# A change to a kernel

A Trainium2 kernel in raw Bass for eight cores. Each change is traced through the code before it is run; then its result is given, and at the end why.

## The inputs

From the reference program:

~~~python
D_MODEL = 2048
BATCH = 4
SEQ = 4096
DEPTH = 1
DEC_BATCH = 2
DEC_SEQ = 8192
D_MIX = D_MODEL
C_CONV = D_MIX // 2
CONV_WIDTH = 31
HEAD_DIM = 128
N_HEADS = (D_MIX - C_CONV) // HEAD_DIM
N_KV_HEADS = 2
GROUP = N_HEADS // N_KV_HEADS
WINDOW = 128
BLOCK = 128
ROPE_THETA = 10000.0
NORM_EPS = 1e-6
LN_EPS = 1e-5
D_ATTN = N_HEADS * HEAD_DIM
D_KV = N_KV_HEADS * HEAD_DIM
SPLITS = (C_CONV, C_CONV, C_CONV, D_ATTN, D_KV, D_KV, D_ATTN)
D_IN_PROJ = 3 * C_CONV + 2 * D_ATTN + 2 * D_KV
def setup_inputs(seed: int = 0) -> dict:
    key = jax.random.key(seed)
    ks = jax.random.split(key, 14)
    f32 = jnp.float32
    return {
        "x_prompt": jax.random.normal(ks[0], (BATCH, SEQ, D_MODEL), f32),
        "x_sample": jax.random.normal(ks[1], (DEC_BATCH, DEC_SEQ, D_MODEL), f32),
        "norm_g": 1.0 + 0.02 * jax.random.normal(ks[2], (DEPTH, D_MODEL), f32),
        "w_in": jax.random.normal(ks[3], (DEPTH, D_MODEL, D_IN_PROJ), f32) * D_MODEL ** -0.5,
        "w_dw": jax.random.normal(ks[4], (DEPTH, CONV_WIDTH, C_CONV), f32) * CONV_WIDTH ** -0.5,
        "b_dw": 0.02 * jax.random.normal(ks[5], (DEPTH, C_CONV), f32),
        "conv_ln_g": 1.0 + 0.02 * jax.random.normal(ks[6], (DEPTH, C_CONV), f32),
        "conv_ln_b": 0.02 * jax.random.normal(ks[7], (DEPTH, C_CONV), f32),
        "w_pw": jax.random.normal(ks[8], (DEPTH, C_CONV, C_CONV), f32) * C_CONV ** -0.5,
        "attn_sink": jax.random.normal(ks[9], (DEPTH, N_HEADS), f32),
        "w_out": jax.random.normal(ks[10], (DEPTH, D_MIX, D_MODEL), f32) * D_MIX ** -0.5,
        "final_norm_g": 1.0 + 0.02 * jax.random.normal(ks[11], (D_MODEL,), f32),
    }
~~~

## The kernel

This version passes the check below. Parts that the changes do not touch are left out, as marked.

~~~python
import math
from contextlib import ExitStack
import numpy as np
import concourse.bass as bass
import concourse.mybir as mybir
from concourse.bass_utils import run_bass_kernel_spmd
F32 = mybir.dt.float32
BF16 = mybir.dt.bfloat16
ALU = mybir.AluOpType
AF = mybir.ActivationFunctionType
NCORES = 8
D = 2048
OWN = 4096
STREAM = OWN + 256
NT = 8
NSLOT = 32
RING = 10
SCALE = 1.0 / math.sqrt(128.0)
G_N, LN_G, LN_B, SINK, B_DW = 0, 16, 24, 32, 40
NV = 40 + 256
RING_BASE, HT_BASE, CONST_BASE, ZONE = 16512, 98432, 131200, 134400
W0_ORDER = [(j, s) for j in range(NT) for s in range(10)]
FRONT = [1, 2, 3, 4, 0, 33] + list(range(5, 33))
# ... lines 24 to 33 stand in the diff
def front_home(n):
    if n < 4:
        return 0, n
    if n < 6:
        return -1, n - 4
    return (n - 6) // 4 + 1, (n - 6) % 4
def fronts_before(j):
    return 4 if j == 0 else 6 + 4 * j
LAG = 5
AHEAD = 4
STAT_STEP = 6
def stat_pairs(t):
    return {STAT_STEP: ((0, 1), (2, 3)), STAT_STEP + 1: ((4, 5), (6, 7))}.get(t, ((), ()))
LN0_FIRST = 9
TAIL_PW = {1: 68, 3: 69, 5: 70, 7: 71}
TAIL_OUT = {0: 72}
def ln0_chunk(t):
    c, odd = divmod(t - LN0_FIRST, 2)
    return c if 0 <= c < 8 and not odd else None
def unit(n):
    j, i = divmod(n, 8)
    return j, i % 4, i // 4
def rbuf(n):
    return n % 3
def tensor_order():
    o = []
    def front(n):
        o.extend([("ht", n, 0), ("ht", n, 1)])
    def attention(t, part):
        n = t - LAG
        if part == 0 and 0 <= n < 64:
            o.extend([("sc", n, hh) for hh in range(4)])
        if part == 1:
            if 2 <= n < 66:
                o.extend([("pt", n - 2, 0), ("pt", n - 2, 1)])
            if 3 <= n < 67:
                o.append(("pv", n - 3))
    def stats(j, cs):
        if 0 in cs:
            o.extend([("s1", j), ("s2", j)])
    for n in range(4):
        front(n)
    for j, s in W0_ORDER:
        if (j, s) == (0, 0):
            o.extend([("v", 0, 0), ("k", 0, 0), ("k", 0, 1)])
        elif (j, s) == (0, 1):
            o.append(("v", 0, 1))
        elif s == 0:
            o.extend([("k", j, 0), ("k", j, 1)])
        elif s == 1:
# ... lines 84 to 95 stand in the diff
    for t in range(64 + AHEAD):
        a, b = stat_pairs(t)
        if t < 64:
            o.append(("q", t))
        stats(0, a)
        attention(t, 0)
        if t >= AHEAD:
            o.append(("ag", t - AHEAD))
        stats(0, b)
        attention(t, 1)
        if t == STAT_STEP + 1:
            o.append(("release", 0))
    for oc in range(8):
        o.append(("pw", 0, oc))
        if oc in TAIL_PW:
            attention(TAIL_PW[oc], 0)
            attention(TAIL_PW[oc], 1)
    for j in range(NT):
        for f in range(16):
            o.append(("out", j, f))
            if f < 4 and j + 1 < NT:
                stats(j + 1, (2 * f, 2 * f + 1))
            if j == 0 and f in TAIL_OUT:
                attention(TAIL_OUT[f], 0)
                attention(TAIL_OUT[f], 1)
            if f == 4 and j + 1 < NT:
                o.append(("release", j + 1))
            if f == 14 and j + 1 < NT:
                o.extend([("pw", j + 1, oc) for oc in range(8)])
    return o
def bank_plan():
    bank, before, value, last, done, b, held = {}, {}, {}, {}, 0, 7, set()
    for key in tensor_order():
        if key[0] == "release":
            held.clear()
            continue
        b = (b + 1) % 8
        while b in held:
            b = (b + 1) % 8
        bank[key], before[key], last[b] = b, last.get(b), key
        if key[0] in ("s1", "s2"):
            held.add(b)
        else:
            done += 1
            value[key] = done
    return bank, before, value
def th_order():
    o = []
    for j, s in W0_ORDER:
        if s == 0:
# ... lines 146 to 155 stand in the diff
        if t < 64:
            o.append(("q", t))
        if t >= AHEAD:
            o.append(("ag", t - AHEAD))
    for j in range(1, NT):
        o.extend([("ln", j, c) for c in range(8)])
    return o
def tt_order():
    o = []
# ... lines 165 to 171 stand in the diff
    for j in range(1, NT):
        o.extend([("ln", j, c) for c in range(8)])
    return o
def ordinals(keys):
    return {k: n for n, k in enumerate(keys)}
def slot_last_fill(L):
    if L == 0:
        return ("k", NT - 1, 1)
    if L == 1:
        return ("v", NT - 1, 1)
    if L < 10:
        return ("glu", NT - 1, L - 2)
    if L < 14:
        return ("cg", NT - 1, 2 * (L - 10) + 1)
    h = (L - 14) // 2
    return ("q", 56 + 2 * h + 1) if L % 2 == 0 else ("ag", 56 + 2 * h + 1)
def build_nc():
    nc = bass.Bass("TRN2", target_bir_lowering=False)
    xs = nc.dram_tensor("xs", [STREAM, D], F32, kind="ExternalInput").ap()
    wsl = nc.dram_tensor("wsl", [NSLOT, 128, 4096], F32, kind="ExternalInput").ap()
    toep = nc.dram_tensor("toep", [8, 128, 2048], F32, kind="ExternalInput").ap()
    cvec_d = nc.dram_tensor("cvec", [128, NV], F32, kind="ExternalInput").ap()
    gfin_d = nc.dram_tensor("gfin", [128, D], F32, kind="ExternalInput").ap()
    ident_d = nc.dram_tensor("ident", [128, 128], F32, kind="ExternalInput").ap()
    masks_d = nc.dram_tensor("masks", [128, 3 * 384], F32, kind="ExternalInput").ap()
    cs_d = nc.dram_tensor("cs", [128, 2, STREAM], F32, kind="ExternalInput").ap()
    y = nc.dram_tensor("y", [OWN, D], F32, kind="ExternalOutput").ap()
    ht_d = nc.dram_tensor("ht_d", [NT, 128, 8192], BF16).ap()
    kt_d = nc.dram_tensor("kt_d", [128, 2, STREAM], BF16).ap()
    v_d = nc.dram_tensor("v_d", [128, 34, 256], BF16).ap()
    hx_d = nc.dram_tensor("hx_d", [8, 128, NT, 544], BF16).ap()
    cg_d = nc.dram_tensor("cg_d", [NT, 128, 8, 512], BF16).ap()
    hc_d = nc.dram_tensor("hc_d", [NT, 128, 8, 512], BF16).ap()
    mx_d = nc.dram_tensor("mx_d", [NT, 128, 8, 512], BF16).ap()
    bank_of, fill_before, unit_value = bank_plan()
    th_n, tt_n = ordinals(th_order()), ordinals(tt_order())
    th_keys, tt_keys = th_order(), tt_order()
    glu_n = ordinals([k for k in th_keys if k[0] in ("glu", "vgh")])
    krope_n = ordinals([k for k in tt_keys if k[0] in ("k", "kh")])
    tr_n = ordinals([(j, s - 2) for j, s in W0_ORDER if s >= 2])
    v_n = ordinals([k for k in tensor_order() if k[0] in ("v", "vh")])
    rope_n = ordinals([k for k in tt_keys if k[0] in ("k", "kh", "q")])
    r_users = {b: [n for n in range(32) if rbuf(n) == b] for b in range(3)}
    with ExitStack() as es:
        at = lambda name, off, shape, dt: nc.alloc_sbuf_tensor_at(name, shape, dt, offset=off)
        sem = lambda name: es.enter_context(nc.semaphore(name))
        ps = lambda name, shape, dt: es.enter_context(nc.psum_tensor(name, shape, dt))
        C, Z = CONST_BASE, ZONE
# ... lines 220 to 240 left out
        khst = at("khst", Z + 40960, [128, 2, 256], BF16)
        vhst = at("vhst", Z + 41984, [128, 2, 256], BF16)
        csh = at("csh", Z + 43008, [128, 2, 256], F32)
# ... lines 244 to 246 left out
        hst = at("hst", Z + 66560, [128, 8, 544], BF16)
        S = [at(f"S{i}", Z + 75264 + 8704 * i, [128, 8, 32, 17], BF16) for i in range(2)]
# ... lines 249 to 284 left out
        const_in, csh_in, gfin_in, mask_in = sem("const_in"), sem("csh_in"), sem("gfin_in"), sem("mask_in")
        xin_in = [sem(f"xin_in{i}") for i in range(4)]
        w_in_sem = [sem(f"w_in{i}") for i in range(RING)]
# ... lines 288 to 309 left out
        const_done, ms_done, ht_done, glu_done, tr_done = sem("const_done"), sem("ms_done"), sem("ht_done"), sem("glu_done"), sem("tr_done")
        rope_cos, rope_sin, krope_done, qrope_done = sem("rope_cos"), sem("rope_sin"), sem("krope_done"), sem("qrope_done")
# ... lines 312 to 317 left out
        fsq_done, xn_done, glu_tanh, swap_done, v_done = sem("fsq_done"), sem("xn_done"), sem("glu_tanh"), sem("swap_done"), sem("v_done")
# ... lines 319 to 321 left out
        mhalf_set, pow_done, fin_pow, tail_done = sem("mhalf_set"), sem("pow_done"), sem("fin_pow"), sem("tail_done")
        tb_zero, tb_done = sem("tb_zero"), sem("tb_done")
        def emptied(key):
# ... lines 325 to 327 left out
            if kind in ("k", "kh", "q"):
                return rope_cos, rope_n[key] + 1
            if kind in ("v", "vh"):
# ... lines 331 to 333 left out
            if kind == "vgh":
# ... lines 335 to 352 left out
        def t_user(key):
            kind, a = key[0], key[1:]
            if kind in ("k", "kh"):
                return krope_done, krope_n[key] + 1
            if kind in ("glu", "vgh"):
# ... lines 358 to 367 left out
        def x_home(n):
            if n < 4:
                return xin4[n], xin_in[n], 16
            return xin[n % 2], xin_in[n % 2], 16 * (n // 2)
# ... lines 372 to 376 left out
        def _(e):
# ... lines 378 to 385 left out
            def load_cs0(j):
                if j < NT:
                    if j >= 2:
                        e.wait_ge(krope_done, krope_n[("k", j - 2, 1)] + 1)
# ... lines 390 to 406 left out
            def load_hx(c):
                if c >= 8:
                    return
                if c < 2:
# ... lines 411 to 413 left out
                    e.wait_ge(krope_done, len(krope_n))
# ... lines 415 to 460 left out
                    e.wait_ge(pe_unit, unit_value[("sc", 63, 3)])
                else:
                    e.wait_ge(pe_unit, unit_value[("out", j - 2, 15)])
                e.dma_start(out=mixC[j % 2][:, :, :], in_=cg_d[j, :, :, :]).then_inc(mixc_in[j % 2], 16)
            def load_mixm(j):
                if j >= NT:
                    return
                if j == 0:
                    e.wait_ge(pe_unit, unit_value[("ag", 63)])
                elif j == 1:
                    e.wait_ge(ogate_done, 64)
                else:
                    e.wait_ge(pe_unit, unit_value[("out", j - 2, 15)])
                e.wait_ge(mix_out[0], 16 * (j + 1))
                e.wait_ge(mix_out[1], 16 * (j + 1))
                e.dma_start(out=mixM[j % 2][:, :, :], in_=mx_d[j, :, :, :]).then_inc(mixm_in[j % 2], 16)
            def load_r(n):
                if n >= 32:
                    return
                b = rbuf(n)
                i = r_users[b].index(n)
                if i > 0:
                    e.wait_ge(y_out[b], 16 * i)
                elif b == 0:
                    e.wait_ge(pe_unit, unit_value[("sc", 55, 3)])
                elif b == 1:
                    e.wait_ge(ogate_done, 56)
                else:
                    e.wait_ge(pnorm_done, 256)
                    e.wait_ge(pe_unit, unit_value[("pt", 63, 1)])
                e.dma_start(out=r[b][:, :], in_=xs[128 + 128 * n:256 + 128 * n, :]).then_inc(r_in[b], 16)
            def store_y(n):
                b = rbuf(n)
                e.wait_ge(fin_done, n + 1)
                e.dma_start(out=y[128 * n:128 * n + 128, :], in_=r[b][:, :]).then_inc(y_out[b], 16)
            load_x(0)
            e.dma_start(out=identf[:, 0:128], in_=ident_d).then_inc(const_in, 16)
            e.dma_start(out=cv[:, :], in_=cvec_d).then_inc(const_in, 16)
            load_x(1)
# ... lines 500 to 507 stand in the diff
            e.dma_start(out=csh[:, :, 128:256], in_=cs_d[:, :, STREAM - 128:STREAM]).then_inc(csh_in, 16)
            for j, s in W0_ORDER:
                for n in next_fronts(j, s):
                    load_x(n + 2)
                if (j, s) == (0, 7):
                    load_cs0(1)
                    store_ht(0)
                if s == 0:
                    e.wait_ge(krope_done, krope_n[("k", j, 1)] + 1)
                    e.dma_start(out=kt_d[:, :, 128 + 512 * j:640 + 512 * j], in_=kst[j % 2][:, :, :]).then_inc(k_out[j % 2], 16)
                    load_cs0(j + 2)
                elif s == 1:
                    e.wait_ge(v_done, v_n[("v", j, 1)] + 1)
                    e.dma_start(out=v_d[:, 1 + 4 * j:5 + 4 * j, :], in_=vst[j % 2][:, :, :]).then_inc(v_out[j % 2], 16)
                else:
                    c = s - 2
                    if j > 0:
                        e.wait_ge(tr_done, tr_n[(j, c)] + 1)
                        store_s(j - 1, c)
                    if j == NT - 1:
                        store_s(j, c)
                        if c == 0:
# ... lines 530 to 536 stand in the diff
                    e.wait_ge(v_done, v_n[("vh",)] + 1)
                    e.dma_start(out=v_d[:, 0, :], in_=vhst[:, 0, :]).then_inc(halo_out, 16)
                    e.dma_start(out=v_d[:, 33, :], in_=vhst[:, 1, :]).then_inc(halo_out, 16)
                if fronts(j, s) and (fronts(j, s)[-1] - 5) % 4 == 0 and fronts(j, s)[-1] > 5:
                    store_ht(front_home(fronts(j, s)[-1])[0])
            def store_hc(c):
                e.wait_ge(trb_done, 4 * (c + 1))
                e.dma_start(out=hc_d[:, :, c, :].rearrange("t p x -> p t x"), in_=hcs[:, :].rearrange("p (t x) -> p t x", t=NT)).then_inc(hc_out, 16)
            for j in range(NT):
                load_ht(j + 1)
                if j == NT - 1:
                    load_cs2(0)
                    load_cs2(1)
                    e.wait_ge(halo_out, 64)
                    load_win(0)
                e.wait_ge(cgate_done, 8 * j + 4)
                e.dma_start(out=cg_d[j, :, 0:4, :], in_=cgs[:, 0:4, :]).then_inc(cg_out[0], 16)
                if j > 0:
                    store_hc(j - 1)
                e.wait_ge(cgate_done, 8 * j + 8)
                e.dma_start(out=cg_d[j, :, 4:8, :], in_=cgs[:, 4:8, :]).then_inc(cg_out[1], 16)
                load_hx(j + 2)
            store_hc(NT - 1)
            e.wait_ge(hc_out, 128)
            e.wait_ge(pe_unit, unit_value[("cg", NT - 1, 7)])
            e.dma_start(out=hcp[:, :, :], in_=hc_d[0, :, :, :]).then_inc(hcp_in, 16)
            load_win(1)
            e.wait_ge(cg_out[0], 128)
            e.wait_ge(cg_out[1], 128)
            e.dma_start(out=maskb[:, :, :].rearrange("p m k -> p (m k)"), in_=masks_d).then_inc(mask_in, 16)
            def mix_of_step(t):
                h, rest = divmod(t - LAG - 7, 4)
                if h >= 0 and rest == 0:
                    store_mix(h // 2, h % 2)
            load_ht(9)
            for t in range(64 + AHEAD):
                j, s = divmod(t, 8)
                if s == 0 and 2 <= j < NT:
                    load_win(j)
                if s == AHEAD and 1 <= j < NT - 1:
# ... lines 577 to 615 left out
        def _(e):
            def load_w(L):
                wait_slot_free(e, L)
                e.dma_start(out=wsb[L % RING][:, :], in_=wsl[L, :, :]).then_inc(w_in_sem[L % RING], 16)
            def rms_pow(n):
                if n < 4:
                    e.wait_ge(ms_done, n + 1)
                else:
                    e.wait_ge(fsq_done, n + 1 - len(DVE_SQUARES))
                    e.tensor_scalar(out=ssq[:, n % 8:n % 8 + 1], in0=ssq[:, n % 8:n % 8 + 1], scalar1=1.0 / D, scalar2=1e-6, op0=ALU.mult, op1=ALU.add).then_inc(pms_done, 1)
                    e.wait_ge(pms_done, n - 3)
                e.tensor_tensor(out=ssq[:, n % 8:n % 8 + 1], in0=ssq[:, n % 8:n % 8 + 1], in1=mhalf[:, 0:1], op=ALU.pow).then_inc(pow_done, 1)
            def load_tc(c):
                if c < 8:
                    if c >= 2:
                        e.wait_ge(tb_done, 4 * (c - 1))
                    else:
                        e.wait_ge(halo_out, 64)
                        e.wait_ge(krope_done, krope_n[("kh", 1)] + 1)
                    e.dma_start(out=Tc[c % 2][:, :, :].rearrange("p a b -> p (a b)"), in_=toep[c, :, :]).then_inc(tc_in[c % 2], 16)
            def spread(c):
                if c >= 8:
                    return
                e.wait_ge(tc_in[c % 2], 16 * (c // 2 + 1))
                if c < 2:
                    e.wait_ge(tb_zero, 2)
                    e.wait_ge(tail_done, 56)
                else:
                    e.wait_ge(pe_unit, unit_value[("cv", c - 2, 7)])
                for q in range(4):
                    e.wait_ge(tb_done, 4 * c + q)
                    e.tensor_copy(out=Tb[c % 2][32 * q:32 * q + 32, :, :, 32 * q:32 * q + 32].rearrange("p a s t -> p (a s) t"),
                                  in_=Tc[c % 2][32 * q:32 * q + 32, :, :]).then_inc(tb_done, 1)
            e.memset(mhalf[:, :], -0.5).then_inc(mhalf_set, 1)
            e.wait_ge(mhalf_set, 1)
            e.wait_ge(xin_in[0], 16)
            load_w(0)
            for n in range(4):
                rms_pow(n)
                if n == 1:
                    e.wait_ge(xin_in[3], 16)
                    load_w(1)
            load_w(2)
# ... lines 659 to 671 stand in the diff
                        load_tc(0)
                        load_tc(1)
                        for i in range(2):
                            e.memset(Tb[i][:, :, :, :].rearrange("p a s t -> p (a s t)").bitcast(F32), 0.0).then_inc(tb_zero, 1)
                    if s == 4:
                        spread(0)
                        load_tc(2)
                    if s == 6:
                        spread(1)
                        load_tc(3)
                    if s < 4:
                        load_w(RING + s)
            for j in range(NT):
                if j < 6:
                    e.wait_ge(pe_unit, unit_value[("cg", j, 0)])
                    load_w(14 + j)
                if j == NT - 1:
                    load_w(20)
                    load_w(21)
                spread(j + 2)
                load_tc(j + 4)
            e.wait_ge(hcp_out, 16)
            for L in range(22, NSLOT):
                load_w(L)
            e.wait_ge(tb_done, 32)
            for n in range(32):
                e.wait_ge(fin_ms, n + 1)
                e.tensor_tensor(out=ssq2[:, n % 4:n % 4 + 1], in0=ssq2[:, n % 4:n % 4 + 1], in1=mhalf[:, 0:1], op=ALU.pow).then_inc(fin_pow, 1)
        @block.tensor
        def _(e):
            def claim(key):
                if fill_before[key] is not None:
                    s, v = emptied(fill_before[key])
                    e.wait_ge(s, v)
                return banks[bank_of[key]]
            def weights(L):
                e.wait_ge(w_in_sem[L % RING], 16 * (L // RING + 1))
                return wsb[L % RING]
            def transpose_x(n):
                e.wait_ge(xn_done, n + 1)
                for u in range(2):
                    pb = claim(("ht", n, u))[:, :].bitcast(BF16)
                    for i in range(8):
                        ins = e.transpose(out=pb[:, i * 128:(i + 1) * 128], in_=xn[n % 2][:, (8 * u + i) * 128:(8 * u + i + 1) * 128], identity=identb[:, :])
                    ins.then_inc(pe_unit, 1)
            def project(key, wt, col, src, t0, n):
                pb = claim(key)
                w3 = wt[:, :].rearrange("p (k c) -> p k c", k=16)
# ... lines 720 to 722 left out
            def value_blocks(key, wt, src, t0):
                pb = claim(key)
                w3 = wt[:, :].rearrange("p (k c) -> p k c", k=16)
# ... lines 726 to 729 left out
            def glu_halo(c, wt):
                key = ("vgh", c)
                pb = claim(key)
                w3 = wt[:, :].rearrange("p (k c) -> p k c", k=16)
                for i in range(2):
                    for k in range(16):
                        ins = e.matmul(pb[:, 32 * i:32 * i + 32], lhsT=w3[:, k, 128 * i:128 * i + 128], rhs=hTe[:, k, 112:144], start=(k == 0), stop=(k == 15))
                ins.then_inc(pe_unit, 1)
# ... lines 738 to 787 left out
            def pointwise(j, oc):
                wt = weights(22 + oc // 4)
# ... lines 790 to 794 left out
                w8 = wt[:, :].rearrange("p (k c) -> p k c", k=8)
# ... lines 796 to 798 left out
            def output(j, f):
                blk, cg = divmod(f, 4)
                pb = claim(("out", j, f))
                if f == 0:
                    e.wait_ge(pw_done, 8 * j + 8)
                for kh in range(2):
                    if f == 0 and kh == 1:
                        e.wait_ge(mixm_in[j % 2], 16 * (j // 2 + 1))
                    w8 = weights(24 + 2 * cg + kh)[:, :].rearrange("p (k c) -> p k c", k=8)
                    for k in range(8):
                        ins = e.matmul(pb[:, :], lhsT=(mixC, mixM)[kh][j % 2][:, k, blk * 128:blk * 128 + 128], rhs=w8[:, k, :], start=(kh == 0 and k == 0), stop=(kh == 1 and k == 7))
                ins.then_inc(pe_unit, 1)
            def key_half(kc, u):
                pb = claim(("k", 0, kc)) if u == 0 else banks[bank_of[("k", 0, kc)]]
                w3 = weights(0)[:, :].rearrange("p (k c) -> p k c", k=16)
                for k in range(16):
                    ins = e.matmul(pb[:, 256 * u:256 * u + 256], lhsT=w3[:, k, 128 * kc:128 * kc + 128], rhs=hT[0][:, k, 256 * u:256 * u + 256], start=(k == 0), stop=(k == 15))
                if u == 1:
                    ins.then_inc(pe_unit, 1)
            e.wait_ge(const_done, 1)
            transpose_x(0)
            transpose_x(1)
            e.wait_ge(ht_done, 4)
            for kc in range(2):
                key_half(kc, 0)
            transpose_x(2)
            transpose_x(3)
            value_blocks(("v", 0, 0), weights(1), hT[0], 0)
            for j, s in W0_ORDER:
                wt = weights(s)
                e.wait_ge(ht_done, 2 * fronts_before(j))
                if (j, s) == (0, 0):
                    for kc in range(2):
                        key_half(kc, 1)
                elif (j, s) == (0, 1):
                    value_blocks(("v", 0, 1), wt, hT[0], 256)
                elif s == 0:
                    for kc in range(2):
                        project(("k", j, kc), wt, 128 * kc, hT[j % 2], 0, 512)
                elif s == 1:
                    for u in range(2):
                        value_blocks(("v", j, u), wt, hT[j % 2], 256 * u)
# ... lines 841 to 855 stand in the diff
                    project(("cg", j, oc), weights(10 + oc // 2), 128 * (oc % 2), hT[j % 2], 0, 512)
                    if oc == 0:
                        e.wait_ge(hx_in[j % 2], 16 * (j // 2 + 1))
                        e.wait_ge(tb_done, 4 * j + 4)
                    conv_group(j, oc)
            for t in range(64 + AHEAD):
                a, b = stat_pairs(t)
                if t < 64:
                    j, s = divmod(t, 8)
                    e.wait_ge(ht_in[j % 2], 64 + 16 * (j // 2 + 1))
                    project(("q", t), weights(14 + 2 * (s // 2)), 128 * (s % 2), hT[j % 2], 0, 512)
                statistics(0, a)
                attention(t, 0)
                if t >= AHEAD:
                    j, s = divmod(t - AHEAD, 8)
                    project(("ag", t - AHEAD), weights(15 + 2 * (s // 2)), 128 * (s % 2), hT[j % 2], 0, 512)
                statistics(0, b)
                attention(t, 1)
            for oc in range(8):
                pointwise(0, oc)
                if oc in TAIL_PW:
                    attention(TAIL_PW[oc], 0)
                    attention(TAIL_PW[oc], 1)
            for j in range(NT):
                for f in range(16):
                    output(j, f)
                    if f < 4 and j + 1 < NT:
                        statistics(j + 1, (2 * f, 2 * f + 1))
                    if j == 0 and f in TAIL_OUT:
                        attention(TAIL_OUT[f], 0)
                        attention(TAIL_OUT[f], 1)
                    if f == 14 and j + 1 < NT:
                        for oc in range(8):
                            pointwise(j + 1, oc)
        @block.scalar
        def _(e):
            def rms_square(n):
                xb, landed, v = x_home(n)
                e.wait_ge(landed, v)
                if n >= 2:
# ... lines 896 to 913 left out
            def half_tanh(key, c0, n, done):
                t = take_th(key)
                e.wait_ge(pe_unit, unit_value[key])
                e.activation(out=t[:, 0:n], in_=banks[bank_of[key]][:, c0:c0 + n], func=AF.Tanh, scale=0.5).then_inc(done, 1)
# ... lines 918 to 965 left out
                e.wait_ge(ln_tanh, 8 * j + c + 1)
                e.activation(out=t1[:, :], in_=t1[:, :], func=AF.Identity, bias=cv[:, LN_B + c:LN_B + c + 1], scale=cv[:, LN_G + c:LN_G + c + 1]).then_inc(ln_aff, 1)
            def final_square(j, f):
                blk, cg = divmod(f, 4)
                n = 4 * j + blk
                e.wait_ge(res_done, 16 * j + f + 1)
                if 16 * j + f > 0:
                    e.wait_ge(fin_sq, 16 * j + f)
                if n >= 2:
                    e.wait_ge(fin_sum, n - 1)
                e.activation(out=junk[:, :], in_=r[rbuf(n)][:, 512 * cg:512 * cg + 512], func=AF.Square,
                             accum_out=ssqc[:, 4 * (n % 2) + cg:4 * (n % 2) + cg + 1]).then_inc(fin_sq, 1)
            def w2_step(t):
                n = t - LAG
                if 3 <= n < 67:
                    pt_copy(n - 3)
                if 2 <= n < 66:
                    normalise(n - 2)
                if t < 64:
                    swap_halves(("q", t), 512)
                if 1 <= n < 65:
                    exps(n - 1)
                if ln0_chunk(t - 1) is not None:
                    ln_silu(0, ln0_chunk(t - 1))
                if AHEAD <= t < 64 + AHEAD:
                    half_tanh(("ag", t - AHEAD), 0, 512, ag_tanh)
            for n in range(4):
                rms_square(n)
                rms_scale(n)
            for j, s in W0_ORDER:
                for n in next_fronts(j, s):
                    rms_square(n)
                if s == 0:
                    for kc in range(2):
                        swap_halves(("k", j, kc), 512)
                elif s == 1:
                    if j >= 2:
                        e.wait_ge(v_out[j % 2], 16 * (j // 2))
                    for u in range(2):
# ... lines 1005 to 1016 stand in the diff
                for oc in range(8):
                    half_tanh(("cg", j, oc), 0, 512, cg_tanh)
            for t in range(64 + AHEAD):
                squares(0, stat_pairs(t)[0])
                w2_step(t)
                squares(0, stat_pairs(t)[1])
                if t == STAT_STEP + 1:
                    inverse_deviation(0)
            for oc in range(8):
                if oc in TAIL_PW:
                    w2_step(TAIL_PW[oc])
            for j in range(NT):
                if j + 1 < NT:
                    squares(j + 1, (0, 1))
                for f in range(16):
                    final_square(j, f)
                    if j + 1 < NT:
                        if f < 3:
                            squares(j + 1, (2 * f + 2, 2 * f + 3))
                        if f == 3:
                            inverse_deviation(j + 1)
                        if 4 <= f <= 11:
                            ln_silu(j + 1, f - 4)
                    if j == 0 and f in TAIL_OUT:
                        w2_step(TAIL_OUT[f])
        @block.vector
        def _(e):
            def mean_square(n):
                if n in DVE_SQUARES:
                    xb, landed, v = x_home(n)
                    e.wait_ge(landed, v)
                    if n != DVE_SQUARES[0]:
                        e.wait_ge(dsq_done, DVE_SQUARES.index(n))
                    e.scalar_tensor_tensor(out=hst[:, 0:4, 0:512], in0=xb[:, :].rearrange("p (a b) -> p a b", a=4), scalar=1.0,
                                           in1=xb[:, :].rearrange("p (a b) -> p a b", a=4), op0=ALU.mult, op1=ALU.mult,
                                           accum_out=ssq[:, n % 8:n % 8 + 1]).then_inc(dsq_done, 1)
                    e.wait_ge(dsq_done, DVE_SQUARES.index(n) + 1)
                else:
                    e.wait_ge(fsq_done, n + 1 - len([m for m in DVE_SQUARES if m < n]))
                e.tensor_scalar(out=ssq[:, n % 8:n % 8 + 1], in0=ssq[:, n % 8:n % 8 + 1], scalar1=1.0 / D, scalar2=1e-6, op0=ALU.mult, op1=ALU.add).then_inc(ms_done, 1)
# ... lines 1057 to 1074 left out
            def rope(key, n, table, out_ap, done):
                pb, t1, t, m = banks[bank_of[key]], take_tt(key), th[th_n[key] % 2], rope_n[key]
                e.wait_ge(swap_done, m + 1)
                e.tensor_tensor(out=t1[:, 0:n], in0=pb[:, 0:n], in1=table[:, 0, 0:n], op=ALU.mult).then_inc(rope_cos, 1)
                e.tensor_tensor(out=t[:, 0:n], in0=t[:, 0:n], in1=table[:, 1, 0:n], op=ALU.mult).then_inc(rope_sin, 1)
                e.wait_ge(rope_cos, m + 1)
                e.wait_ge(rope_sin, m + 1)
                e.tensor_tensor(out=out_ap, in0=t1[:, 0:n], in1=t[:, 0:n], op=ALU.add).then_inc(done, 1)
            def glu(j, c):
                key = ("glu", j, c)
                e.wait_ge(glu_tanh, glu_n[key] + 1)
                if j > 0:
                    e.wait_ge(tail_done, tail_n[(j - 1, c)] + 1)
                e.scalar_tensor_tensor(out=hst[:, c, 16:528], in0=th[th_n[key] % 2][:, :], scalar=1.0, in1=banks[bank_of[("val", j, c)]][:, :],
                                       op0=ALU.add, op1=ALU.mult).then_inc(glu_done, 1)
            def glu_halo(c):
                key = ("vgh", c)
                t, pb = th[th_n[key] % 2], banks[bank_of[key]]
                e.wait_ge(glu_tanh, glu_n[key] + 1)
                e.scalar_tensor_tensor(out=hst[:, c, 0:16], in0=t[:, 0:16], scalar=1.0, in1=pb[:, 0:16], op0=ALU.add, op1=ALU.mult)
                e.scalar_tensor_tensor(out=hst[:, c, 528:544], in0=t[:, 16:32], scalar=1.0, in1=pb[:, 16:32], op0=ALU.add, op1=ALU.mult).then_inc(glu_done, 1)
            def polyphase(j, c):
                last = glu_n[("vgh", c) if j == 0 else ("glu", j, c)]
                e.wait_ge(glu_done, last + 1)
                if j >= 2:
                    e.wait_ge(s_out[j % 2][c], 16 * (j // 2))
                if j > 0:
                    e.transpose(out=S[(j - 1) % 2][:, c, :, 16:17].rearrange("p c u -> p u c"), in_=hst[:, c, 0:32].rearrange("p (u t) -> p u t", t=32))
                n = 17 if j == NT - 1 else 16
                e.transpose(out=S[j % 2][:, c, :, 0:n].rearrange("p c u -> p u c"),
                            in_=hst[:, c, 0:32 * n].rearrange("p (u t) -> p u t", t=32)).then_inc(tr_done, 1)
# ... lines 1106 to 1125 left out
            def q_rope(t):
# ... lines 1127 to 1131 left out
                rope(("q", t), 512, cs2[j % 2], qT[j % 2][:, s, :], qrope_done)
# ... lines 1133 to 1231 left out
                                       op0=ALU.mult, op1=ALU.mult).then_inc(pw_done, 1)
            def residual(j, f):
                blk, cg = divmod(f, 4)
                n = 4 * j + blk
                b = rbuf(n)
                if cg == 0:
                    e.wait_ge(r_in[b], 16 * (r_users[b].index(n) + 1))
                e.wait_ge(pe_unit, unit_value[("out", j, f)])
                rc = r[b][:, 512 * cg:512 * cg + 512]
                e.tensor_tensor(out=rc, in0=rc, in1=banks[bank_of[("out", j, f)]][:, :], op=ALU.add).then_inc(res_done, 1)
            def final(n):
                e.wait_ge(fin_sq, 4 * n + 4)
                if n == 0:
                    e.wait_ge(gfin_in, 16)
                s = ssq2[:, n % 4:n % 4 + 1]
                e.tensor_reduce(out=s, in_=ssqc[:, 4 * (n % 2):4 * (n % 2) + 4], op=ALU.add, axis=mybir.AxisListType.X).then_inc(fin_sum, 1)
                e.wait_ge(fin_sum, n + 1)
                e.tensor_scalar(out=s, in0=s, scalar1=1.0 / D, scalar2=1e-6, op0=ALU.mult, op1=ALU.add).then_inc(fin_ms, 1)
                e.wait_ge(fin_pow, n + 1)
                rb = r[rbuf(n)]
                e.scalar_tensor_tensor(out=rb[:, :], in0=rb[:, :], scalar=s, in1=gfin[:, :], op0=ALU.mult, op1=ALU.mult).then_inc(fin_done, 1)
            tail_n = ordinals([(j, s - 2) for j, s in W0_ORDER if s >= 2 and j < NT - 1])
            e.wait_ge(const_in, 32)
            e.tensor_copy(out=identb[:, :], in_=identf[:, 0:128])
            e.memset(onesln[:, :], 1.0 / 1024.0)
            e.tensor_scalar(out=sinks[:, :], in0=cv[:, SINK:SINK + 8], scalar1=1.0 / SCALE, scalar2=None, op0=ALU.mult)
            e.tensor_scalar(out=hl[:, :], in0=cv[:, LN_G:LN_G + 16], scalar1=0.5, scalar2=None, op0=ALU.mult).then_inc(const_done, 1)
            e.wait_ge(const_done, 1)
            for n in (0, 2):
                mean_square(n)
                mean_square(n + 1)
                norm_gain(n)
                norm_gain(n + 1)
            for j, s in W0_ORDER:
                if s == 0:
                    e.wait_ge(cs0_in[j % 2], 16 * (j // 2 + 1))
                    if j >= 2:
                        e.wait_ge(k_out[j % 2], 16 * (j // 2))
                    for kc in range(2):
# ... lines 1271 to 1285 stand in the diff
            for j in range(NT):
                for oc in range(8):
                    conv_gate(j, oc)
                    conv_out(j, oc)
                conv_back(j)
            e.wait_ge(trb_done, 32)
            for t in range(64 + AHEAD):
                w2_step(t)
                if t == STAT_STEP + 1:
                    ln_statistics(0)
                if t == STAT_STEP + 2:
                    ln_mean(0)
            for oc in range(8):
                pw_gate(0, oc)
                if oc in TAIL_PW:
                    w2_step(TAIL_PW[oc])
            for j in range(NT):
                for f in range(16):
                    residual(j, f)
                    if j + 1 < NT:
                        if f == 3:
                            ln_statistics(j + 1)
                        if f == 4:
                            ln_mean(j + 1)
                        if 4 <= f <= 11:
                            ln_first(j + 1, f - 4)
                            if f > 4:
                                ln_second(j + 1, f - 5)
                        if f == 11:
                            ln_second(j + 1, 7)
                    if j == 0 and f in TAIL_OUT:
                        w2_step(TAIL_OUT[f])
                    if f % 4 == 1 and 4 * j + f // 4 > 0:
                        final(4 * j + f // 4 - 1)
                    if f == 14 and j + 1 < NT:
                        for oc in range(8):
                            pw_gate(j + 1, oc)
            final(31)
    return nc
def _slot(m):
# ... lines 1326 to 1328 left out
def _build_slots(w_in, w_pw, w_out):
# ... lines 1330 to 1341 left out
    for i in range(4):
        for kh in range(2):
            sl[24 + 2 * i + kh] = _slot(w_out[1024 * kh:1024 * (kh + 1), 512 * i:512 * (i + 1)])
# ... lines 1345 to 1361 left out
def kernel(x_prompt, x_sample, norm_g, w_in, w_dw, b_dw, conv_ln_g, conv_ln_b, w_pw, attn_sink, w_out, final_norm_g):
# ... lines 1363 to 1382 left out
    for c in range(NCORES):
# ... lines 1384 to 1399 left out
        in_maps.append({"xs": xs, "wsl": slots, "toep": toep, "cvec": cvec, "gfin": gfin, "ident": ident,
# ... lines 1401 to 1408 left out
~~~

## The check

Each version is built for the chip and then run in the instruction-level simulator with its race detector on. The run must end, and the outputs must be finite and agree with the reference within bounds. A version can fail by a data race, a semaphore race, a deadlock, NaN or inf, wrong values, a read of memory that it has not written, or a refusal by the build. The simulator fills memory that was never written with NaN and refuses most reads of bytes that still belong to an earlier tile.

## Change 1, to the kernel above

~~~diff
--- before.py
+++ after.py
@@ -24,10 +24,15 @@
 DVE_SQUARES = [1, 3]
 def fronts(j, s):
     if j == 0:
-        return {1: [4, 5], 2: [6], 4: [7], 6: [8], 8: [9]}.get(s, [])
+        return {2: [4, 5], 4: [6], 6: [7], 7: [8], 8: [9]}.get(s, [])
     if j < NT - 1 and s in (2, 4, 6, 8):
         return [6 + 4 * j + s // 2 - 1]
     return []
+HALO = (0, 3)
+def first_chunks(j, s):
+    if j > 0:
+        return (s - 2,)
+    return {2: (), 3: (0, 1)}.get(s, (s - 2,))
 def next_fronts(j, s):
     i = W0_ORDER.index((j, s)) + 1
     return fronts(*W0_ORDER[i]) if i < len(W0_ORDER) else []
@@ -84,12 +89,12 @@
             o.extend([("v", j, 0), ("v", j, 1)])
         else:
             o.extend([("val", j, s - 2), ("glu", j, s - 2)])
-            if j == 0:
-                o.append(("vgh", s - 2))
+        if (j, s) == HALO:
+            o.extend([("kh", 0), ("kh", 1), ("vh",)])
+        if j == 0 and s >= 2:
+            o.extend([("vgh", c) for c in first_chunks(j, s)])
         for n in fronts(j, s):
             front(n)
-        if (j, s) == (0, 1):
-            o.extend([("kh", 0), ("kh", 1), ("vh",)])
     for j in range(NT):
         for oc in range(8):
             o.extend([("cg", j, oc), ("cv", j, oc)])
@@ -146,10 +151,10 @@
             o.extend([("k", j, 0), ("k", j, 1)])
         elif s > 1:
             o.append(("glu", j, s - 2))
-            if j == 0:
-                o.append(("vgh", s - 2))
-        if (j, s) == (0, 1):
+        if (j, s) == HALO:
             o.extend([("kh", 0), ("kh", 1)])
+        if j == 0 and s >= 2:
+            o.extend([("vgh", c) for c in first_chunks(j, s)])
     for j in range(NT):
         o.extend([("cg", j, oc) for oc in range(8)])
     for t in range(64 + AHEAD):
@@ -165,7 +170,7 @@
     for j, s in W0_ORDER:
         if s == 0:
             o.extend([("k", j, 0), ("k", j, 1)])
-        if (j, s) == (0, 1):
+        if (j, s) == HALO:
             o.extend([("kh", 0), ("kh", 1)])
     for t in range(64):
         o.append(("q", t))
@@ -500,8 +505,9 @@
             e.wait_ge(xin_in[1], 16)
             load_x(2)
             load_x(3)
-            e.wait_ge(w_in_sem[0], 16)
+            e.wait_ge(xin_in[3], 16)
             load_cs0(0)
+            e.wait_ge(w_in_sem[1], 16)
             load_x(4)
             load_x(5)
             e.dma_start(out=csh[:, :, 0:128], in_=cs_d[:, :, 0:128]).then_inc(csh_in, 16)
@@ -530,7 +536,7 @@
                             load_ht(0)
                         if c >= 2 and c < 4:
                             load_hx(c - 2)
-                if (j, s) == (0, 1):
+                if (j, s) == HALO:
                     e.wait_ge(krope_done, krope_n[("kh", 1)] + 1)
                     e.dma_start(out=kt_d[:, :, 0:128], in_=khst[:, :, 0:128]).then_inc(halo_out, 16)
                     e.dma_start(out=kt_d[:, :, STREAM - 128:STREAM], in_=khst[:, :, 128:256]).then_inc(halo_out, 16)
@@ -659,13 +665,13 @@
             for j, s in W0_ORDER:
                 for n in next_fronts(j, s):
                     rms_pow(n)
-                if s >= 2 and j < NT - 1:
-                    c = s - 2
-                    e.wait_ge(tr_done, tr_n[(j, c)] + 1)
-                    e.tensor_copy(out=hst[:, c, 0:16], in_=hst[:, c, 512:528]).then_inc(tail_done, 1)
                 if j == 0 and s + 3 < RING:
                     e.wait_ge(w_in_sem[s + 1], 16)
                     load_w(s + 3)
+                if s >= 2 and j < NT - 1:
+                    for c in first_chunks(j, s):
+                        e.wait_ge(tr_done, tr_n[(j, c)] + 1)
+                        e.tensor_copy(out=hst[:, c, 0:16], in_=hst[:, c, 512:528]).then_inc(tail_done, 1)
                 if j == NT - 1:
                     if s == 1:
                         e.wait_ge(pe_unit, unit_value[("ht", 33, 1)])
@@ -841,15 +847,16 @@
                 else:
                     project(("val", j, s - 2), wt, 0, hT[j % 2], 0, 512)
                     project(("glu", j, s - 2), wt, 128, hT[j % 2], 0, 512)
-                    if j == 0:
-                        glu_halo(s - 2, wt)
-                for n in fronts(j, s):
-                    transpose_x(n)
-                if (j, s) == (0, 1):
+                if (j, s) == HALO:
                     e.wait_ge(ht_done, 12)
                     for kc in range(2):
                         project(("kh", kc), weights(0), 128 * kc, hTe, 0, 256)
                     value_blocks(("vh",), weights(1), hTe, 0)
+                if j == 0 and s >= 2:
+                    for c in first_chunks(j, s):
+                        glu_halo(c, weights(2 + c))
+                for n in fronts(j, s):
+                    transpose_x(n)
             for j in range(NT):
                 e.wait_ge(ht_in[j % 2], 16 * (j // 2 + 1))
                 for oc in range(8):
@@ -1005,12 +1012,13 @@
                         v_copy(("v", j, u), vst[j % 2][:, 2 * u:2 * u + 2, :])
                 else:
                     half_tanh(("glu", j, s - 2), 0, 512, glu_tanh)
-                    if j == 0:
-                        half_tanh(("vgh", s - 2), 32, 32, glu_tanh)
-                if (j, s) == (0, 1):
+                if (j, s) == HALO:
                     for kc in range(2):
                         swap_halves(("kh", kc), 256)
                     v_copy(("vh",), vhst[:, :, :])
+                if j == 0 and s >= 2:
+                    for c in first_chunks(j, s):
+                        half_tanh(("vgh", c), 32, 32, glu_tanh)
                 for n in next_fronts(j, s):
                     rms_scale(n)
             for j in range(NT):
@@ -1271,15 +1279,16 @@
                         rope(("k", j, kc), 512, cs0[j % 2], kst[j % 2][:, kc, :], krope_done)
                 elif s >= 2:
                     glu(j, s - 2)
-                    if j == 0:
-                        glu_halo(s - 2)
-                    polyphase(j, s - 2)
+                    if (j, s) == HALO:
+                        e.wait_ge(csh_in, 32)
+                        for kc in range(2):
+                            rope(("kh", kc), 256, csh, khst[:, kc, :], krope_done)
+                    for c in first_chunks(j, s):
+                        if j == 0:
+                            glu_halo(c)
+                        polyphase(j, c)
                 for n in fronts(j, s):
                     norm_gain(n)
-                if (j, s) == (0, 1):
-                    e.wait_ge(csh_in, 32)
-                    for kc in range(2):
-                        rope(("kh", kc), 256, csh, khst[:, kc, :], krope_done)
             for c in range(8):
                 e.wait_ge(s_out[0][c], 64)
                 e.wait_ge(s_out[1][c], 64)
~~~

### Trace

1. The hunks, in order.
   - `fronts(0, s)`: from {1:[4,5],2:[6],4:[7],6:[8],8:[9]} to {2:[4,5],4:[6],6:[7],7:[8],8:[9]}; new `HALO = (0, 3)` and `first_chunks`.
   - `tensor_order`, `th_order`, `tt_order`: kh and vh move from (0,1) to (0,3); vgh(0) and vgh(1) both fall at (0,3).
   - Sync queue: load_cs0(0) waits `xin_in[3]`, load_x(4) waits `w_in_sem[1]`; the halo stores move to (0,3).
   - Pool queue: `load_w(s + 3)` goes ahead of the tail copies, which loop over `first_chunks`.
   - Tensor, scalar, vector: the halo work moves to (0,3), before vgh and before fronts.

2. Is the new order the same on every queue? At (0,2) tensor runs val0, glu0, then fronts 4,5. At (0,3) it runs val1, glu1, kh0, kh1, vh, vgh0, vgh1. `tensor_order` appends the same sequence, with front(n) after. `th_order` gives glu1, kh0, kh1, vgh0, vgh1; scalar runs half_tanh glu1, the two swaps, v_copy, half_tanh vgh0, vgh1. Vector runs glu(0,1), the kh ropes, glu_halo(0), polyphase(0,0), glu_halo(1), polyphase(0,1). `tt_order` has k00, k01, kh0, kh1, k10: vector agrees. The plans match.

3. Do kh and vh read filled `hTe`? `W0_ORDER` is j-major, so (0,2) transposes 4 and 5 into home -1 = `hTe`. Kh waits `ht_done` 12, which is 2 per front times 6. Their copies on vector follow in fronts(0,2), through `norm_gain`. `fronts_before(1)` = 10: fronts 4..9 are placed by (0,8), before (1,0). The wait closes the read.

4. `tr_n` is `ordinals([(j, s - 2) for j, s in W0_ORDER if s >= 2])`: (0,0)=0, (0,1)=1, (0,2)=2. Vector's transposes come as polyphase(0,0), (0,1) at (0,3), then (0,2) at (0,4). The order is kept, so `tr_done` counts still name the right chunk. Pool's tail copies run c=0,1 at s=3; `tail_n` order is likewise kept.

5. `glu_n` filters `th_keys` for glu and vgh: glu0=0, glu1=1, vgh0=2, vgh1=3, glu2=4, vgh2=5. Scalar increments `glu_tanh` in this order. On vector, `glu_done` rises glu0, glu1, vgh0, vgh1: polyphase(0,0) waits 3, polyphase(0,1) waits 4. Both follow the right vgh. The first halo write in `glu_halo` has no increment of its own, but in-order completion behind the second is the existing form, and both end before a held transpose of the same tile begins by the `glu_done` wait.

6. Two `th` buffers: does a tile get reused early? `th` goes by `th_n % 2`: k00 0, k01 1, glu0 0, glu1 1, kh0 0, kh1 1, vgh0 0, vgh1 1, glu2 0. Reuse waits for the user of the key two before, through `t_user` and `take_th`, partly left out. Glu(0,1) precedes ropes on vector; kh1 waits glu1's `glu_done`; vgh0 waits `krope_done` for kh0. Scalar could need vector progress, but vector reaches those ropes without needing vgh. No cycle here.

7. PSUM reuse: which eight-bank cycle arises? From val0: val0, glu0, ht4a, ht4b, ht5a, ht5b, val1, glu1, then kh0 reuses val0's bank, kh1 glu0's, vh ht4a's, vgh0 ht4b's, vgh1 ht5a's. Val0 is emptied by vector's glu(0,0), at (0,2), before any (0,3) item. Ht copies are at `norm_gain`/left-out code on (0,2). At (0,4): val2 takes ht5b, glu2 takes val1, ht6a takes glu1, ht6b takes kh0. All users run earlier than the tensor needs without needing later tensor work. No cycle.

8. `hTe` later users: vgh0..7 read `hTe[:, k, 112:144]` after front 5; all of j=0 vgh's are at s≥3. `glu_halo(c, weights(2 + c))` for c=0 at s=3 waits `w_in_sem[2]` at 16. The weight in slot 2 must remain until then: refills of slots 0..3 come at j = NT-1 through `load_w(RING + s)`, whose `wait_slot_free` uses `slot_last_fill` of j=7. Safe.

9. The Pool queue. Initially load_w(0), rms_pow 0..3 with load_w(1) at n=1 after `xin_in[3]`, load_w(2). In the loop: (0,0): waits `w_in_sem[1]`, loads 3. (0,1): next_fronts gives rms_pow(4), rms_pow(5); then waits `w_in_sem[2]`, loads 4. rms_pow(4) waits `fsq_done` ≥ 3: squares of 0, 2, 4. Scalar issues rms_square(4) at (0,1) after v copies? In the scalar loop next_fronts precedes `if s == 0`, so at (0,1) it runs before v_copy, after the k swaps. It waits on `xin_in[0]` for x 4. Load_x(4) on sync: now waits `w_in_sem[1]` ≥ 16, which pool issues after rms_pow(1), needing `ms_done` 2 and `xin_in[3]`. Sync issued load_x(3) before. No cycle.

10. x_home(4) uses xin[0], semaphore `xin_in[0]`, value 16·2 = 32. x 4 to 9 still load by `next_fronts` with load_x(n+2): sync's (0,1) loads x 6, 7; (0,3) x 8; (0,5) x 9; (0,6) x 10; (0,7) x 11. Buffer 0 for 6 waits on xn of 4, in left-out lines; the usual order x n+2 after front n's readers is pow-dependent. On sync at (0,1), load_x(6) may block until x 4 is read by square and scale; scale(4) runs on scalar at the end of (0,1). Sync then stores v for j=0 at (0,1), not needed earlier. Store k at (0,0) precedes and needs `krope_done` for k01: vector's (0,0) ropes need `cs0_in`, from load_cs0(0), already issued. Fine.

11. Is `xin4` space aliased with `cs0`, or `csh`? The address lines of `xin4` and `cs0` are left out. If cs0 overlaid x 4-area, nothing printed shows it. Bandwidth only, as far as printed.

12. Consecutive fronts at (0,6),(0,7),(0,8): `ssq` slot n % 8; front 8 reuses slot 0, 9 slot 1, old uses finished. rms_pow's `pms_done` wait n-3 gives 1 for n=4 and counts on. `fsq_done` n+1-2 holds. `xn[n % 2]` gating of `rms_scale` is left out; scale(8) at scalar's (0,6) end needs tensor's front 6, done at (0,4). Scale(9) at (0,7) needs front 7 from (0,6). Scale(10) belongs to (1,2). Fine. Scalar's next_fronts at (0,7) squares 9, needing x 9, loaded by sync at (0,5).

13. Sync at (0,7): `store_ht(0)` and load_cs0(1). Then is the store of ht home 1 triggered right? `fronts[-1]` 9: (9-5)%4 = 0, store_ht(1) at (0,8). The same front at the same step. `store_ht(0)` and the hTe use are untouched.

14. Sync's halo stores at (0,3): inside the loop s=3, j=0, no store_s as j is 0. They wait `krope_done` for kh1 (`krope_n` = 3, so 4) and `v_n[("vh",)]` + 1. Order in `tensor_order`: v00, v01, vh: 3. Scalar copies in this order. kst stores for j=1 wait `krope_n` of k11 + 1 = 6. `halo_out` reaches 64, as its later users wait. Before (0,3), sync (0,1) loads x 7 via load_x, waiting for x 5's reading at scalar (0,1): no dependency on halo.
    At (0,3) sync does load_x(8) for next front 6 before the halo store: needs x 6 consumed by scalar's scale(6) at the end of (0,3), needing xn of front 4, done. Fine.

15. `hst` is the junk output of mean_square(1) and (3): vector runs both before glu, and 0:4, 0:512 is overwritten. `hst` columns 0:16 of chunk c: glu_halo writes them before polyphase(0,c), pool's tail copy waits `tr_done`, then glu(1,c) waits `tail_done`. Vgh0 now later than glu(0,1), but per-chunk order holds. Column 528:544 is not written again before j=7; the tail copy reads 512:528. Fine.

16. Pool's reorder: at (0,3), rms_pow(6) first, then load_w(6) after `w_in_sem[4]`, then tail copies. rms_pow(6) waits `fsq_done` 5, from scalar's (0,3) start. Tail copies wait for `tr_done` 1 and 2. Tensor at (0,4) needs slot 4, loaded at (0,1). No pool item waits on work needing a later load: tail c=0,1 needs weights 2 and 3, already issued. At (0,6) load_w(9) is issued before tail 4.

17. `csh_in` 32: both csh loads are issued after load_x(5). Vector waits at (0,3). `r` rope with table csh reads n=256. Fine. Weight 0 and 1 for kh and vh are still in slots.

18. Weighing: no fault found. The riskiest new access is kh reading `hTe` after the moved fronts, closed by `e.wait_ge(ht_done, 12)`, along with the `th` rotation closed by matching orders. Left-out `take_th` and `wait_slot_free` lines are keyed on these order lists. A pass is forecast.

Verdict before the run: it passes the check (chance of passing: 83 in 100).

### Result

The version passed the check. It also gave the right result on a Trainium2 chip.

## Why change 1 passed

A near version failed with a data race:

~~~text
PsumBankConflict: PSUM bank conflict (core 0): Activation READ(bank3) and the earlier PE WRITE(bank3) both use PSUM bank 3, partitions 0-31, and nothing orders them: the earlier instruction is PE instruction #479 and engine Activation is only synchronized with PE instructions through #456.
Prior Instruction I-1840 :  PE Matmult out=[dt.float32@bank3_set:[[512, 128], [1, 32]]] in=[dt.bfloat16@hTe_81_set+3696:[[4096, 128], [1, 32]], dt.bfloat16@ws4_47_set+3584:[[4096, 128], [1, 128]]] start_tensor_calc=False stop_tensor_calc=False tile_size=(128, 128) tile_position=(0, 0) 
[cut]
~~~

From that version to this one:

~~~diff
--- before.py
+++ after.py
@@ -848,6 +848,4 @@
                     project(("val", j, s - 2), wt, 0, hT[j % 2], 0, 512)
                     project(("glu", j, s - 2), wt, 128, hT[j % 2], 0, 512)
-                for n in fronts(j, s):
-                    transpose_x(n)
                 if (j, s) == HALO:
                     e.wait_ge(ht_done, 12)
@@ -858,4 +856,6 @@
                     for c in first_chunks(j, s):
                         glu_halo(c, weights(2 + c))
+                for n in fronts(j, s):
+                    transpose_x(n)
             for j in range(NT):
                 e.wait_ge(ht_in[j % 2], 16 * (j // 2 + 1))
~~~

The place most easily broken is the order in which the tensor queue issues units at (0, 4). `bank_plan` numbers units in `tensor_order`, and readers wait `pe_unit` for that number, so the `pe_unit` increments must follow the list.

By the list, `vgh` 2 is unit 28 in bank 3 and the first half of front 6 is unit 29 in bank 4. The passing code emits `glu_halo(c, weights(2 + c))` before `for n in fronts(j, s): transpose_x(n)`, so the 28th increment is that of `vgh` 2.

The near version emits the transposes first. Steps (0, 2) and (0, 3) are unharmed: `first_chunks` is empty at one, `fronts` at the other. At (0, 4) the 28th increment comes from the first transpose half, so `half_tanh(("vgh", 2), ...)` reads bank 3 unordered with the matmuls.

The message agrees: the matmul uses `ws4`, offset 3584 is k = 14, and from #456 eight more transposes and fifteen matmuls give #479. The rule comes from the code's counting; the PSUM page of the Trainium skill adds that two engines accessing one bank and quadrant at the same time collide on the chip. No chip run of the near version is shown.

The trace in hindsight. The forecast was right. Step 2 decided it: "`tensor_order` appends the same sequence, with front(n) after". It tried only (0, 2) and (0, 3), not (0, 4), where the near version breaks.

Step 7 is false: "ht6a takes glu1, ht6b takes kh0". `vgh` 2 takes glu1's bank 3, ht6a takes kh0's bank 4, ht6b kh1's bank 5.

Step 10 is false: "x 4 to 9 still load by `next_fronts`"; 4 and 5 have their own `load_x` calls, and the loop loads 6 to 11 in j = 0.

Step 12 is false: "Scale(10) belongs to (1,2)"; `next_fronts` runs it at (1, 1).

Step 13 is false where it says that "the hTe use" is untouched: the diff moves the fronts that fill `hTe` from (0, 1) to (0, 2) and the `kh` and `vh` reads of it from (0, 1) to (0, 3).

Steps 3, 6, 7, 8, 10, 11 and 12 rested partly on left-out lines. The pass settles their doubts for this simulator run; the chip result was also right.

To carry over. When work moves between steps of a kernel whose waits are ordinals from a separate order list, compare emission with that list at each step where both moved pieces are non-empty, here (0, 4) first and then (0, 6), (0, 7) and (0, 8), not just the step the move names.
